# A change to a kernel

A Trainium2 kernel in raw Bass. Each change is traced through the code before it is run; then its result is given, and at the end why.

## The inputs

From the reference program:

~~~python
D_MODEL = 2048
BATCH = 1
SEQ = 512
DEPTH = 2
HEAD_DIM = 64
MIX_WIDTH = D_MODEL // 4
BRANCH_W = MIX_WIDTH // 2
N_HEADS = BRANCH_W // HEAD_DIM
N_IN_PARTS = 8
ROPE_THETA = 10000.0
DIL_PAIRS = ((128, 1), (512, 4), (2048, 16))
DIL_STEPS = 128
MOBA_BLOCK = 256
MOBA_TOPK = 3
DIFF_HEAD_DIM = HEAD_DIM // 2
Q_BLOCK = 128
RMS_EPS = 1e-6
N_ODD = DEPTH // 2
DEPTH_2 = 1
D_MIX = D_MODEL
D_A = D_MIX // 4
D_B = D_MIX // 4
D_C = D_MIX // 4
D_D = D_MIX // 4
GDN_HEAD_DIM = 128
GDN_HEADS = D_A // GDN_HEAD_DIM
GDN_CONV = 4
GDN_CHUNK = 64
GDN_CHUNK_LOG2 = 6
LRU_BLOCKS = 8
LRU_BLOCK_DIM = D_B // LRU_BLOCKS
LRU_CONV = 4
LRU_C = 8.0
SGU_GROUPS = 4
SGU_GROUP_DIM = D_C // SGU_GROUPS
SGU_CHUNK = 128
SCONV_WIDTH = 3
D_FF = (D_MODEL * 11) // 4
FFN_CONV = 3
IN_SIZES = (D_A, D_A, D_A, D_A, GDN_HEADS, GDN_HEADS, D_B, D_B, 2 * D_C, D_D, D_D, D_D)
N_IN = 4 * D_A + 2 * GDN_HEADS + 2 * D_B + 2 * D_C + 3 * D_D
EPS = 1e-6
_drawn_inputs = setup_inputs
def setup_inputs(seed=0):
    out = dict(first_inputs(seed))
    for name, value in second_inputs(seed + 1).items():
        if name != "x":
            out[name + "_2"] = value
    return out
def setup_inputs(seed=0):
    import zlib
    import numpy as np
    out = dict(_drawn_inputs(seed))
    spreads = {}
    factors = {'diff_lam': 3.224,
     'diff_subln_g': 6.403,
     'lru_ba_2': 64.0,
     'lru_bx_2': 33.249,
     'sgu_ln_b_2': 22.615,
     'ffn_conv_b_2': 6.853,
     'lru_conv_b_2': 3.219}
    for name, (base, spread) in spreads.items():
        noise = np.random.default_rng([zlib.crc32(name.encode()), seed]).standard_normal(out[name].shape)
        drawn = base * np.exp(spread * noise) if base else spread * noise
        out[name] = __import__('jax').numpy.asarray(drawn.astype(out[name].dtype))
    for name, factor in factors.items():
        out[name] = (out[name] * factor).astype(out[name].dtype)
    return out
~~~

## The kernel

This version passes the check below. Parts that the changes do not touch are left out, as marked.

~~~python
from contextlib import ExitStack
import numpy as np
import concourse.bass as bass
from concourse import mybir
F32 = mybir.dt.float32
F32R = mybir.dt.float32r
ALU = mybir.AluOpType
ACT = mybir.ActivationFunctionType
AX = mybir.AxisListType.X
P128 = 128
D = 2048
S = 512
KT = D // P128
# ... lines 14 to 31 left out
U_QKVZ = U_SC + 4 * M2_QUADS["sc"]
U_WO2 = U_QKVZ + 4 * M2_QUADS["qkvz"]
# ... lines 34 to 68 left out
    same = (p // 64) == (f // 64)
# ... lines 70 to 100 left out
        self.eng, self.sem, self.n, self.loop = eng, sem, 0, None
# ... lines 102 to 108 left out
        i, start, per, first = self.loop
        return i * per + (self.n - first * per)
    def enter(self, i, per, first=0):
        self.loop = (i, self.n, per, first)
    def leave(self, trips):
        _, start, per, _ = self.loop
# ... lines 115 to 132 left out
def two_blocks_kernel(nc, weights, x_in, params, consts, w_ba, alog_dt, lam_rows, sgu_rows, sgu_wsT,
                      lru_wa, lru_wx, out):
    ctx = ExitStack()
    with ctx:
        sems = {}
        def sem(name):
            if name not in sems:
                sems[name] = ctx.enter_context(nc.semaphore(name))
            return sems[name]
# ... lines 142 to 160 left out
        top.at = (top.at + 511) // 512 * 512
        rstd = top.take("rstd", [128, S])
        ROOT_AT = top.at
# ... lines 164 to 171 left out
        H0 = top.at
# ... lines 173 to 175 left out
        ident, ones = head_c[:, 0:128], head_c[:, 128:256]
# ... lines 177 to 218 left out
        conv_out = wconv.take("conv_out", [128, 8, S])
        inv_t = wconv.take("inv_t", [128, 2, S])
        k_be = nc.alloc_sbuf_tensor_at("k_be", [128, 4, S], F32, offset=proj_end)
        w_t = nc.alloc_sbuf_tensor_at("w_t", [128, 4, S], F32, offset=proj_end)
        n_pow = nc.alloc_sbuf_tensor_at("n_pow", [128, 2, S], F32, offset=proj_end + 16 * S)
        nt_pow = nc.alloc_sbuf_tensor_at("nt_pow", [128, 2, S], F32, offset=proj_end + 24 * S)
        N_STATES = 4
        state = nc.alloc_sbuf_tensor_at("state", [128, N_STATES, S], F32, offset=proj_end + 16 * S)
        state_g = nc.alloc_sbuf_tensor_at("state_g", [128, S], F32, offset=ROOT_AT)
        v_new = nc.alloc_sbuf_tensor_at("v_new", [128, 3, 256], F32, offset=proj_end + 32 * S)
# ... lines 229 to 235 stand in the diff
        ba_tok = gs0[:, 128:160]
        beta, gate, g_tmp, exp_g, be, kgs = (gs0[:, 160 + 16 * k:176 + 16 * k] for k in range(6))
        g_sums = gs0[:, 256:320]
# ... lines 239 to 243 left out
        ba_parts = nc.alloc_sbuf_tensor_at("ba_parts", [128, KT, 16], F32R, offset=X0 + 8192 - 1024)
        y2 = nc.alloc_sbuf_tensor_at("y2", [128, 16, S], F32, offset=W0)
        y_acc = nc.alloc_sbuf_tensor_at("y_acc", [128, 16, S], F32, offset=X0)
# ... lines 247 to 263 left out
        ps = ctx.enter_context(nc.psum_tensor("ps", [128, 8, 512], F32))
# ... lines 265 to 269 left out
        PARTS = (0, 1, 2, 4, 5, 6, 3, 7)
        def weight_unit(n):
            for u0 in U_L:
                if u0 <= n < u0 + U_IN:
                    i = n - u0
                    place, half = (i % 2, i // 2) if i < 4 else (i // 2, i % 2)
                    part = PARTS[place]
# ... lines 277 to 299 left out
        def qk_rows(l, n, m):
            r, size = (64 * m, 64) if l == 0 else (64 * (n % 2) + 32 * m, 32)
            return slice(r, r + size)
# ... lines 303 to 313 left out
        Q_T, KEY_T, V_T, Z_T = 8, 0, 4, 12
        sc_sq = conv_out[:, 4:8, :]
        F_DECAY, F_KK, F_KQ, F_P, F_INV, F_K, F_Q, F_W, F_U = 1, 2, 3, 4, 5, 14, 15, 16, 17
        C_BETA, C_QN, C_N, C_PT, C_V, C_K, C_Q, C_W, C_U = 1, 2, 3, 4, 8, 10, 11, 12, 13
# ... lines 318 to 323 stand in the diff
        def par(name, at=0, n=1):
            c = PARAM[name]
            return params_sb[:, c + at:c + at + n]
# ... lines 327 to 331 left out
        w_used = sem("w_used")
# ... lines 333 to 346 left out
        full = {b: sem(f"bank{b}_full") for b in range(4, 8)}
        read = {b: sem(f"bank{b}_read") for b in range(4, 8)}
# ... lines 349 to 355 left out
        def _(sp):
# ... lines 357 to 366 left out
            for n in range(2, U_M2):
                sp.wait_ge(w_ready, n + 1)
                sp.dma_start(raw[:, n % 2, :], weights[weight_unit(n)]).then_inc(raw_landed[n % 2], 16)
                for l in range(2):
                    if n in (U_L[l] + 18, U_L[l] + 19):
                        first = 2 * (n - U_L[l] - 18)
                        sp.wait_ge(w_used, U_L[l] + U_IN + 1)
# ... lines 374 to 382 left out
            for s in range(4):
                sp.wait_ge(w_ready, U_WO2 + s + 1)
                sp.dma_start(raw[:, s % 2, :], weights[U_WO2 + s // 2 + 2 * (s % 2)]).then_inc(raw_landed[s % 2], 16)
# ... lines 386 to 402 left out
        def _(pool):
# ... lines 404 to 451 left out
            pool.memset(gate_x[:, :, :], 0.0).then_inc(sem("zeroed"), 1)
            pool.wait_ge(sem("zeroed"), 1)
# ... lines 454 to 468 left out
                           consts[:, CONST["gdn_masks"]:CONST["gdn_masks"] + 256]).then_inc(sem("mix_c_landed"), 16)
            pool.dma_start(ba_raw, w_ba).then_inc(sem("mix_c_landed"), 16)
            for j in range(2):
# ... lines 472 to 479 stand in the diff
                pool.dma_start(X[:, 4 * k:4 * k + 4, :], x_spill[:, 4 * k:4 * k + 4, :]).then_inc(sem("x_back"), 16)
            add_squares(4, range(14))
            pool.wait_ge(sem("sq_summed"), 6)
# ... lines 483 to 489 left out
            pool.memset(y_acc[:, :, :], 0.0).then_inc(sem("zeroed"), 1)
            pool.wait_ge(w_used, N_UNITS - U_DOWN - U_DOWN + 1)
# ... lines 492 to 507 left out
        def _(pe):
            pe.nop().then_inc(w_used, 1)
# ... lines 510 to 517 left out
            def project_unit(u0, g0, i, s, h0, opening=False, beat=None, between=None, spare=None,
# ... lines 519 to 529 left out
                for k in range(8):
# ... lines 531 to 540 left out
                    if k == 7:
                        mm.then_inc(w_used, 1)
# ... lines 543 to 683 left out
            def project_out(l, beat):
# ... lines 685 to 693 left out
                for q in range(4):
                    u = U_L[l] + U_IN + q
                    pe.wait_ge(w_ready, u + 3)
                    for j in range(4):
# ... lines 698 to 705 left out
                        else:
                            mm.then_inc(w_used, 1)
# ... lines 708 to 769 left out
            def l2_sums():
                for n in range(2):
                    pe.wait_ge(sem("l2_sq"), 4 * n + 4)
                    for t in range(4):
                        mm = pe.matmul(ps[32 * t:32 * t + 32, 6 + n, :], ones[:, 0:32], conv_out[:, 4 * n + t, :], start=True, stop=True)
                    mm.then_inc(sem("l2_sums"), 1)
            def turn_l2():
                for n in range(2):
                    pe.wait_ge(sem("l2_rows"), n + 1)
                    for c in range(4):
                        x = slice(128 * c, 128 * c + 128)
                        mm = turn(ps[:, 6 + n, x], conv_out[:, 4 * n, x])
# ... lines 782 to 788 left out
                mm.then_inc(sem("ba_turned"), 1)
            def sum_gates():
                pe.wait_ge(sem("gate_ready"), 1)
# ... lines 792 to 804 stand in the diff
                        r = slice(64 * j, 64 * j + 64)
                        mm = pe.matmul(o[r, 64 * c:64 * c + 64], v[r, 8 * i + c:8 * i + c + 1].broadcast_to([64, 64]), ident[r, r],
                                       start=True, stop=True)
                return mm
            def products(o, a, b, i):
                for c in range(8):
                    for j in range(2):
                        r = slice(64 * j, 64 * j + 64)
                        mm = pe.matmul(o[r, 64 * c:64 * c + 64], tokens_at(a, i, c)[:, r], tokens_at(b, i, c)[:, r],
                                       start=True, stop=True)
                return mm
            def turn_blocks(b, base, i, half):
                for c in range(4 * half, 4 * half + 4):
                    mm = turn(ps[:, b, 128 * (c % 4):128 * (c % 4) + 128], tokens_at(base, i, c))
                mm.then_inc(full[b], 1)
            def delta_rule(beat):
# ... lines 821 to 824 left out
                for i in range(2):
                    spread(ps[:, 4 + i, :], g_sums, i).then_inc(full[4 + i], 1)
# ... lines 827 to 831 left out
                for i in range(2):
                    pe.wait_ge(read[4 + i], F_KK - 1)
                    products(ps[:, 4 + i, :], KEY_T, KEY_T, i).then_inc(full[4 + i], 1)
                pe.wait_ge(sem("rows_ready"), 1)
                for i in range(2):
                    spread(ps[:, 6 + i, :], b_row, i).then_inc(full[6 + i], 1)
                yield from beat.until(92)
                for i in range(2):
                    pe.wait_ge(read[6 + i], C_QN - 1)
                    spread(ps[:, 6 + i, :], l2_q, i).then_inc(full[6 + i], 1)
                for i in range(2):
                    pe.wait_ge(read[4 + i], F_KQ - 1)
                    products(ps[:, 4 + i, :], KEY_T, Q_T, i).then_inc(full[4 + i], 1)
                yield from beat.until(95)
                for i in range(2):
                    pe.wait_ge(read[4 + i], F_KK)
                    pe.wait_ge(read[6 + i], C_N - 1)
                    for c in range(8):
                        x = slice(64 * c, 64 * c + 64)
                        for j in range(2):
                            r = slice(64 * j, 64 * j + 64)
                            mm = pe.matmul(ps[r, 6 + i, x], nt_pow[r, i, x], ident[r, r], start=True, stop=True)
# ... lines 854 to 874 stand in the diff
                yield from beat.until(118)
                for half in range(2):
                    pe.wait_ge(read[6 + half], C_K - 1)
                    turn_blocks(6 + half, KEY_T, 0, half)
                for half in range(2):
                    pe.wait_ge(read[4 + half], F_K - 1)
                    turn_blocks(4 + half, KEY_T, 1, half)
                for i, (b0, use) in enumerate(((6, C_Q), (4, F_Q))):
                    yield from beat.until(121)
                    for j in range(2):
                        pe.wait_ge(read[b0 + j], use - 1)
                    for c in range(8):
                        for j in range(2):
                            r = slice(64 * j, 64 * j + 64)
                            mm = pe.matmul(ps[:, b0 + j, 64 * c:64 * c + 64], q_row[r, 8 * i + c:8 * i + c + 1].broadcast_to([64, 128]),
                                           ident[r, r], start=True, stop=True)
                            if c == 7:
                                mm.then_inc(full[b0 + j], 1)
                for i, (b0, use) in enumerate(((6, C_W), (4, F_W))):
                    yield from beat.until(123)
                    for j in range(2):
                        pe.wait_ge(read[b0 + j], use - 1)
                        pe.wait_ge(read[4 + j], F_INV + 8)
                        pe.wait_ge(sem("k_taken"), 2 * i + j + 1)
                    for c in range(8):
                        for j in range(2):
# ... lines 901 to 903 left out
                            if c == 7:
                                mm.then_inc(full[b0 + j], 1)
                for i, (b0, use) in enumerate(((6, C_U), (4, F_U))):
                    yield from beat.until(125)
                    for c in range(8):
                        if c % 4 == 0:
                            pe.wait_ge(read[b0 + c // 4], use - 1)
                        for j in range(2):
                            r = slice(64 * j, 64 * j + 64)
                            mm = pe.matmul(ps[r, b0 + c // 4, 128 * (c % 4):128 * (c % 4) + 128], inv_t[r, i, 64 * c:64 * c + 64],
                                           tokens_at(V_T, i, c)[r, :], start=True, stop=True)
                        if c % 4 == 3:
                            mm.then_inc(full[b0 + c // 4], 1)
                yield from beat.until(127)
                for b in range(4, 8):
                    pe.wait_ge(read[b], F_U if b < 6 else C_U)
                add_to_state(0)
            def add_to_state(c):
                for i in range(2):
                    for j in range(2):
                        r = slice(64 * j, 64 * j + 64)
                        v = v_new[r, c % 3, 128 * i:128 * i + 128] if c else tokens_at(V_T, i, 0)[r, :]
                        mm = pe.matmul(ps[:, 5 + j, 128 * i:128 * i + 128], tokens_at(KEY_T, i, c)[r, :], v, start=True, stop=True)
                mm.then_inc(sem("state_add"), 1)
            beat = Beats()
            beat.along(delta_rule(beat))
            for n in range(4):
                for s in range(4):
                    project_unit(U_QKVZ, G_QKVZ, n, s, 32, beat=beat)
                    if (n, s) == (0, 3):
                        pe.wait_ge(sem("lo_part"), 2)
                        for k in range(KT):
                            pe.matmul(ps[0:16, 4, :], ba_parts[:, k, :], h_hi[:, k, :], start=(k == 0), stop=False)
                            mm = pe.matmul(ps[0:16, 4, :], ba_parts[:, k, :], h_lo[:, k, :], start=False, stop=(k == KT - 1))
# ... lines 938 to 940 left out
                        group_norm(2, sc_sq)
                    if (n, s) == (1, 1):
                        turn_ba()
# ... lines 944 to 961 stand in the diff
                o = ps[:, 2 * g + j, :]
                pe.matmul(o, w_hi[:, s % 2, w], h_hi[:, t, :], start=(n == 0), stop=False)
                pe.matmul(o, w_hi[:, s % 2, w], h_lo[:, t, :], start=False, stop=False)
                return pe.matmul(o, w_lo[:, s % 2, w], h_hi[:, t, :], start=False, stop=(n == 15))
            def first_unit_y(n, j):
                if (n, j) == (0, 0):
                    pe.wait_ge(w_ready, U_WO2 + 3)
# ... lines 969 to 972 left out
                if (n, j) == (7, 1):
                    mm.then_inc(w_used, 1)
            for c in range(1, 8):
                x = slice(64 * c, 64 * c + 64)
# ... lines 977 to 1005 stand in the diff
                pe.wait_ge(sem("gdn_sq"), 4)
                for h in range(4):
                    mm = pe.matmul(ps[32 * h:32 * h + 32, 4, :], ones[:, 0:32], conv_out[:, h, :], start=True, stop=True)
                mm.then_inc(sem("gdn_sums"), 1)
# ... lines 1010 to 1016 stand in the diff
                pe.wait_ge(w_ready, U_WO2 + s + 3)
                if s == 1:
                    pe.wait_ge(bank_free, G_WO2 + 1 + 1)
                    pe.wait_ge(sem("o_taken"), 4)
                for n in range(8 * half, 8 * half + 8):
# ... lines 1022 to 1024 left out
                    if n % 8 == 7:
                        mm.then_inc(w_used, 1)
# ... lines 1027 to 1030 left out
            def project_y(i, s):
                g, half = s // 2, s % 2
                pe.wait_ge(w_ready, U_WO2 + 4 * i + s + 3)
# ... lines 1034 to 1045 left out
                mm.then_inc(w_used, 1)
            def project_y_halves():
                pe.wait_ge(w_ready, U_WO2 + 12 + 2 + 3)
# ... lines 1049 to 1059 left out
                mm.then_inc(w_used, 1)
            def project_y_last():
                pe.wait_ge(w_ready, U_WO2 + 12 + 3 + 3)
                for half, cols in enumerate((H1, H2)):
                    for j in range(2):
# ... lines 1065 to 1073 left out
                        mm.then_inc(w_used if half and j else sem("y_tile"), 1)
# ... lines 1075 to 1093 left out
            def ffn_k_tile(s, t, bank, cols=slice(0, S)):
# ... lines 1095 to 1102 left out
                if t % 8 == 7:
                    mm.then_inc(w_used, 1)
# ... lines 1105 to 1127 left out
            def ffn_up(u, g):
                for s in range(8):
# ... lines 1130 to 1141 left out
                    mm.then_inc(w_used, 1)
# ... lines 1143 to 1215 left out
        def _(act):
# ... lines 1217 to 1479 left out
            for n in range(3):
                for s in range(4):
# ... lines 1482 to 1492 left out
                    if (n, s) == (2, 0):
                        act.wait_ge(sem("mix_c_landed"), 16 * 17)
                        A(ba_parts[:, :, 0:8], ba_raw.rearrange("p (k n) -> p k n", n=8), ACT.Copy).then_inc(sem("hi_part"), 1)
# ... lines 1496 to 1506 left out
            def l2_squares(n):
                act.wait_ge(sem("qkv_silu"), 4 * n + 4)
                for t in range(4 * n, 4 * n + 4):
                    A(conv_out[:, t, :], proj[:, (Q_T, KEY_T)[n] + t % 4, PAD:], ACT.Square).then_inc(sem("l2_sq"), 1)
            def take_l2_rows():
                for n in range(2):
                    act.wait_ge(sem("l2_sums"), n + 1)
                    A(conv_out[:, 4 * n, :], ps[:, 6 + n, :], ACT.Copy).then_inc(sem("l2_rows"), 1)
# ... lines 1515 to 1524 left out
            def take_n():
                for i in range(2):
# ... lines 1527 to 1539 stand in the diff
                        act.wait_ge(full[b0 + j], use)
                        A(w_t[:, 2 * i + j, :], ps[:, b0 + j, :], ACT.Copy).then_inc(read[b0 + j], 1)
                for i, (b0, use) in enumerate(((6, C_U), (4, F_U))):
                    for half in range(2):
                        act.wait_ge(full[b0 + half], use)
                        A(proj[:, V_T + i + 2 * half, PAD:], ps[:, b0 + half, :], ACT.Copy).then_inc(read[b0 + half], 1)
# ... lines 1546 to 1596 left out
            act.wait_ge(w_used, U_WO2 + 1)
            act.wait_ge(sem("group_normed"), 3)
            def round_y2(tiles):
# ... lines 1600 to 1616 stand in the diff
            take_o(1)
            act.wait_ge(bank_free, G_WO2 + 2)
            A(proj[:, Z_T:Z_T + 4, PAD:], proj[:, Z_T:Z_T + 4, PAD:], ACT.Silu).then_inc(sem("z_silu"), 1)
            take_o(2)
            take_o(3)
            act.wait_ge(sem("o_taken"), 4)
            for h in range(4):
                A(conv_out[:, h, :], gdn_o[:, h, :], ACT.Square).then_inc(sem("gdn_sq"), 1)
            step_hi(U_WO2, U_WO2 // 2, 1)
            act.wait_ge(sem("gdn_sums"), 1)
            A(conv_out[:, 4, :], ps[:, 4, :], ACT.Sqrt, bias=eps_c, scale=1.0 / GDN_D).then_inc(sem("gdn_root"), 1)
# ... lines 1628 to 1630 left out
            step_hi(U_WO2, U_WO2 // 2, 2)
# ... lines 1632 to 1640 left out
            A(w_hi_ahead[:, :], raw[:, 1, :], ACT.Copy).then_inc(w_hi_ready, 1)
# ... lines 1642 to 1659 left out
            act.wait_ge(w_used, U_WO2 + 16 + 1)
# ... lines 1661 to 1677 left out
            def round_values(seg, b, par_):
                act.wait_ge(sem("f_gated"), seg * 2 + (b + 1))
                A(f_hi[:, par_, 2 * b:2 * b + 2, :], f_val[:, :, :], ACT.Copy).then_inc(sem("f_hi_ready"), 1)
# ... lines 1681 to 1686 left out
            for t in range(4, KT):
# ... lines 1688 to 1691 left out
                if t == 10:
                    act.wait_ge(raw_landed[1], ((U_FFN + 3) // 2 + 1) * 16)
                    A(w_hi[:, 1, :], raw[:, 1, :], ACT.Copy).then_inc(w_hi_ready, 1)
# ... lines 1695 to 1716 left out
            def step_hi_end(n):
                slot = n % 2
                act.wait_ge(raw_landed[slot], (N_UNITS // 2) * 16)
                act.wait_ge(w_used, N_UNITS - 8 + 1)
                A(w_hi_end[:, slot, :], raw[:, slot, :], ACT.Copy).then_inc(w_hi_ready, 1)
# ... lines 1722 to 1740 left out
            for k in range(2):
                act.wait_ge(sem("end_sum"), k + 1)
                A(y_acc[:, 2 * k:2 * k + 2, H2], ps[:, 4 + 2 * k:6 + 2 * k, H1], ACT.Copy).then_inc(sem("out_act"), 1)
        @block.vector
        def _(dve):
# ... lines 1746 to 1783 left out
            def rope(l, beat):
                for n, t in enumerate(ROPED[l]):
# ... lines 1786 to 1790 left out
                    part = rotated[:, n % 4, :]
# ... lines 1792 to 2073 left out
            dve.wait_ge(sem("zeroed"), 1)
# ... lines 2075 to 2135 left out
            for n in range(3):
                for s in range(4):
# ... lines 2138 to 2145 left out
                    if (n, s) == (1, 0):
                        for tt in range(4):
                            dve.wait_ge(sem("sgu_turned"), tt + 1)
# ... lines 2149 to 2163 left out
                    if (n, s) == (2, 0):
                        dve.wait_ge(sem("hi_part"), 2)
                        V.tensor_tensor(ba_parts[:, :, 8:16], ba_raw.rearrange("p (k n) -> p k n", n=8),
                                        ba_parts[:, :, 0:8].bitcast(F32), ALU.subtract).then_inc(sem("lo_part"), 1)
# ... lines 2168 to 2219 left out
            def take_sums():
# ... lines 2221 to 2223 left out
                V.tensor_tensor(kgs, g_sums[:, 16:32], g_sums[:, 0:16], ALU.subtract).then_inc(sem("kgs_log"), 1)
# ... lines 2225 to 2229 left out
            def decay_logs():
                for i in range(2):
                    dve.wait_ge(full[4 + i], F_DECAY)
                    V.tensor_tensor(b64(decay[:, i, :]), b64(ps[:, 4 + i, :]), bc(g_sums[:, 8 * i:8 * i + 8], 64), ALU.subtract)\
                     .then_inc(read[4 + i], 1)
                for i in range(2):
                    dve.wait_ge(read[4 + i], F_DECAY)
# ... lines 2237 to 2247 left out
            def first_powers():
# ... lines 2249 to 2252 left out
                for i in range(2):
                    dve.wait_ge(full[6 + i], C_BETA)
                    V.tensor_tensor(nt_pow[:, i, :], decay[:, i, :], ps[:, 6 + i, :], ALU.mult).then_inc(read[6 + i], 1)
                for i in range(2):
                    dve.wait_ge(read[6 + i], C_BETA)
                    ins = V.tensor_tensor(b64(nt_pow[:, i, :]), b64(nt_pow[:, i, :]), bm(strict64, 8), ALU.mult)
                order.link(ins)
                for i in range(2):
                    dve.wait_ge(full[4 + i], F_KK)
                    V.tensor_tensor(nt_pow[:, i, :], nt_pow[:, i, :], ps[:, 4 + i, :], ALU.mult).then_inc(read[4 + i], 1)
                for i in range(2):
                    dve.wait_ge(read[4 + i], F_KK)
                    V.tensor_tensor(b64(inv_t[:, i, :]), b64(nt_pow[:, i, :]), bm(ident64, 8), ALU.add).then_inc(sem("inv_ready"), 1)
            def first_attn():
                for i in range(2):
                    dve.wait_ge(full[6 + i], C_QN)
                    V.tensor_tensor(attn_t[:, i, :], decay[:, i, :], ps[:, 6 + i, :], ALU.mult).then_inc(read[6 + i], 1)
                for i in range(2):
                    dve.wait_ge(read[6 + i], C_QN)
# ... lines 2272 to 2280 stand in the diff
                    dve.wait_ge(full[6 + 1], C_V + i)
                    V.tensor_tensor(b128(proj[:, V_T + i + 2 * half, PAD:]), b128(ps[:, 6 + half, :]),
                                    bc(beta[:, 8 * i + 4 * half:8 * i + 4 * half + 4], 128), ALU.mult).then_inc(read[6 + half], 1)
            def take_k(i):
                b0, use = ((6, C_K), (4, F_K))[i]
                for half in range(2):
                    dve.wait_ge(full[b0], use)
                    dve.wait_ge(full[b0 + 1], use)
                    cols = slice(8 * i + 4 * half, 8 * i + 4 * half + 4)
                    V.tensor_tensor(b128(k_be[:, 2 * i + half, :]), b128(ps[:, b0 + half, :]), bc(be[:, cols], 128), ALU.mult)\
                     .then_inc(sem("k_taken"), 1)
                    V.tensor_tensor(b128(proj[:, KEY_T + i + 2 * half, PAD:]), b128(ps[:, b0 + half, :]), bc(kgs[:, cols], 128), ALU.mult)\
                     .then_inc(read[b0 + half], 1)
            def scale_q(i):
                b0, use = ((6, C_Q), (4, F_Q))[i]
                for j in range(2):
                    dve.wait_ge(full[b0 + j], use)
                    q = proj[:, Q_T + i:Q_T + i + 3:2, PAD:].rearrange("p f (c n) -> p f c n", n=128)[:, :, :, 64 * j:64 * j + 64]
                    V.tensor_tensor(q, q, ps[:, b0 + j, :].rearrange("p (f c n) -> p f c n", f=2, n=64), ALU.mult)\
                     .then_inc(read[b0 + j], 1)
            def take_pair(u, s, tile0):
                dve.wait_ge(w_used, u + s + 1 + 1)
# ... lines 2303 to 2305 left out
            for n in range(4):
                for s in range(4):
# ... lines 2308 to 2361 left out
                    if (n, s) == (3, 2):
# ... lines 2363 to 2366 left out
                        take_k(1)
                        dve.wait_ge(sem("rows_ready"), 2)
                        scale_q(0)
                        scale_q(1)
                    if (n, s) == (3, 3):
                        dve.wait_ge(sem("state_add"), 1)
                        V.tensor_copy(state[:, 1, :].rearrange("p (j n) -> p j n", j=2), ps[:, 5:7, 0:256])\
                         .then_inc(sem("state_ready"), 1)
            def low_y(n):
                t = Y_ORDER[n]
                dve.wait_ge(h_hi_ready, 48 + n + 1)
                V.tensor_tensor(h_lo[:, t, :], Y[:, t, :], h_hi[:, t, :].bitcast(F32), ALU.subtract).then_inc(h_ready, 1)
            low_y(0)
            for c in range(1, 8):
                dve.wait_ge(sem("w_state"), c)
                if c >= 3:
# ... lines 2383 to 2389 stand in the diff
                                               state[:, c % N_STATES, :].rearrange("p (h n) -> p h n", h=4),
                                               bc(g_last[:, c:32:8], 128), ALU.mult))
                    dve.wait_ge(sem("state_add"), c + 1)
                    V.tensor_tensor(state[:, (c + 1) % N_STATES, :].rearrange("p (j n) -> p j n", j=2),
                                    state_g[:, :].rearrange("p (j n) -> p j n", j=2), ps[:, 5:7, 0:256], ALU.add)\
                     .then_inc(sem("state_ready"), 1)
                low_y(c)
                if c in (2, 3):
                    dve.wait_ge(w_used, U_WO2 + 1)
                    ins = V.tensor_tensor(proj[:, Z_T + c, PAD:PAD + S], ps[:, c, :], rstd[:, :], ALU.mult)
                    if c == 3:
                        ins.then_inc(bank_free, 1)
            step_lo(U_WO2, 0)
            for n in range(8, 12):
                low_y(n)
            step_lo(U_WO2, 1)
            dve.wait_ge(sem("gdn_root"), 1)
            V.reciprocal(conv_out[:, 4, :], conv_out[:, 4, :]).then_inc(sem("gdn_factor"), 1)
            dve.wait_ge(sem("z_silu"), 1)
            for h in range(4):
                dve.wait_ge(sem("gdn_rows"), h + 1)
                order.link(V.scalar_tensor_tensor(out=Y[:, h, :], in0=gdn_o[:, h, :], scalar=par("gdn_norm"),
# ... lines 2412 to 2416 left out
            for s in range(2, 4):
                step_lo(U_WO2, s)
                dve.wait_ge(w_used, U_WO2 + s + 2)
                V.tensor_copy(y2[:, 2 * s - 4:2 * s - 2, :], ps[:, 2 * s - 4:2 * s - 2, :]).then_inc(bank_free, 1)
            def y_quad(i):
                for s in range(4):
                    step_lo(U_WO2 + 4 * i, s)
                    if s % 2:
                        dve.wait_ge(w_used, U_WO2 + 4 * i + s + 1 + 1)
# ... lines 2426 to 2428 left out
            for s in range(4):
                step_lo(U_WO2 + 12, s)
                if s == 1:
                    dve.wait_ge(w_used, U_WO2 + 12 + s + 1 + 1)
# ... lines 2433 to 2436 left out
            V.tensor_tensor(w_lo_ahead[:, :], raw[:, 1, :], w_hi_ahead[:, :].bitcast(F32), ALU.subtract).then_inc(w_ready, 1)
# ... lines 2438 to 2493 left out
            def ffn_take(u, s, c):
                dve.wait_ge(w_used, u + s + 1 + 1)
# ... lines 2496 to 2498 left out
            def ffn_take_first(s, bank, dst):
                dve.wait_ge(w_used, U_FFN + s + 1 + 1)
# ... lines 2501 to 2516 left out
            def ffn_split(seg, b, par_):
# ... lines 2518 to 2520 left out
                V.tensor_tensor(f_lo[:, par_, 2 * b:2 * b + 2, :], f_val[:, :, :],
                                f_hi[:, par_, 2 * b:2 * b + 2, :].bitcast(F32), ALU.subtract).then_inc(f_ready, 1)
# ... lines 2523 to 2530 left out
            def ffn_down(u, seg, before):
                for q in range(4):
# ... lines 2533 to 2537 left out
                    for j in range(4):
                        if j < 3:
                            dve.wait_ge(down_tile, seg * 12 + (3 * q + j + 1))
                        else:
                            dve.wait_ge(w_used, u + q + 1 + 1)
# ... lines 2543 to 2568 left out
            ffn_take_first(5, 4, hid)
            step_lo(U_FFN, 7)
            ffn_group(0, 1, 0, 0)
# ... lines 2572 to 2578 stand in the diff
                    u = U_FFN + 8 + 12 * e + 24 * i
                    ffn_up(u, 2 * i + (1 + e), 1 - e)
                    ffn_down(u + 8, 2 * i + e, before=(2 * i + (1 + e), 1 - e))
                order.leave((SEGS - 1) // 2)
            def step_lo_end(n):
                dve.wait_ge(w_hi_ready, n + 1)
                V.tensor_tensor(w_lo_end[:, n % 2, :], raw[:, n % 2, :], w_hi_end[:, n % 2, :].bitcast(F32),
                                ALU.subtract).then_inc(w_ready, 1)
# ... lines 2587 to 2685 left out
~~~

## The check

Each version is built for the chip and then run in the instruction-level simulator with its race detector on. The run must end, and the outputs must be finite and agree with the reference within bounds. A version can fail by a data race, a semaphore race, a deadlock, NaN or inf, wrong values, a read of memory that it has not written, or a refusal by the build. The simulator fills memory that was never written with NaN and refuses most reads of bytes that still belong to an earlier tile.

## Change 1, to the kernel above

~~~diff
--- before.py
+++ after.py
@@ -229,7 +229,6 @@
         decay = nc.alloc_sbuf_tensor_at("decay", [128, 2, S], F32, offset=(W0 + 12 * (PAD + S) * 4 + 31) // 32 * 32)
         attn_t = nc.alloc_sbuf_tensor_at("attn_t", [128, 2, S], F32, offset=SQUARES_AT)
         gdn_o = nc.alloc_sbuf_tensor_at("gdn_o", [128, 4, S], F32, offset=H0)
-        attn_z = nc.alloc_sbuf_tensor_at("attn_z", [128, 4, S], F32, offset=H0 + 4 * KT * S)
         gs0 = nc.alloc_sbuf_tensor_at("gdn_small", [128, 1024], F32, offset=X0)
         gdn_c = nc.alloc_sbuf_tensor_at("gdn_c", [128, 6, 128], F32, offset=X0 + 4096)
         ba_raw = gs0[:, 0:128]
@@ -318,6 +317,10 @@
         def tokens_at(base, i, c):
             return proj[:, base + i + 2 * (c // 4), PAD + 128 * (c % 4):PAD + 128 * (c % 4) + 128]
         GDN_D = 128
+        def chunks(t, f):
+            return t[:, :, :].rearrange("p i (c f n) -> p f (i c) n", f=2, n=64)[:, f, :, :]
+        def woven_bank(b):
+            return ps[:, b, :].rearrange("p (c n) -> p c n", n=64)
         x1 = nc.dram_tensor("x1", (128, KT, S), F32, kind="Internal").ap()
         x_spill = nc.dram_tensor("x_spill", (128, KT, S), F32, kind="Internal").ap()
         x_spill2 = nc.dram_tensor("x_spill2", (128, KT, S), F32, kind="Internal").ap()
@@ -472,8 +475,6 @@
                 pool.dma_start(alog_sb[64 * j:64 * j + 64, :].rearrange("p (k h) -> p k h", k=2),
                                alog_dt.rearrange("(k h) -> k h", k=2)[:, 2 * j:2 * j + 2].partition_broadcast(64))\
                  .then_inc(sem("mix_c_landed"), 16)
-            pool.wait_ge(w_used, U_WO2 + 1)
-            pool.memset(attn_z[:, :, :], 0.0).then_inc(sem("zeroed"), 1)
             pool.wait_ge(h_ready, 64)
             pool.wait_ge(sem("x_spilled"), 128)
             for k in range(4):
@@ -792,13 +793,21 @@
                 for k in range(4):
                     mm = pe.matmul(ps[:, 4, 16 * k:16 * k + 16], gdn_c[:, k, :], gate, start=True, stop=True)
                 mm.then_inc(sem("g_summed"), 1)
-            def packed(o, lhs, rhs):
-                for c in range(8):
-                    x = slice(64 * c, 64 * c + 64)
-                    for j in range(2):
-                        r = slice(64 * j, 64 * j + 64)
-                        mm = pe.matmul(o[r, x], lhs[r, x], rhs[r, x], start=True, stop=True)
-                return mm
+            def woven(b, i, c):
+                return ps[:, b + c % 2, 256 * i + 64 * (c // 2):256 * i + 64 * (c // 2) + 64]
+            def packed(b, lhs, rhs, cross, add=False):
+                for i in range(2):
+                    for c in range(0, 8, 2):
+                        for part in range(1 + add):
+                            for f in range(2):
+                                x = slice(64 * (c + f), 64 * (c + f) + 64)
+                                for j in range(2):
+                                    r = slice(64 * j, 64 * j + 64)
+                                    to = 64 * (j ^ f) if cross else 64 * j
+                                    mm = pe.matmul(woven(b, i, c + f)[to:to + 64, :], ident[r, r] if part else lhs[r, i, x],
+                                                   rhs[r, i, x], start=(part == 0), stop=(part == add))
+                                if (i, c, part) == (1, 6, add):
+                                    mm.then_inc(full[b + f], 1)
             def spread(o, v, i):
                 for c in range(8):
                     for j in range(2):
@@ -854,21 +863,21 @@
                     mm.then_inc(full[6 + i], 1)
                 for it in range(5):
                     yield from beat.until(97 + 4 * it)
-                    for i in range(2):
-                        pe.wait_ge(read[6 + i], C_PT + it - 1)
-                        pe.wait_ge(read[4 + i], F_P + 2 * it - 1)
-                        packed(ps[:, 4 + i, :], nt_pow[:, i, :], n_pow[:, i, :]).then_inc(full[4 + i], 1)
-                        if it < 4:
-                            packed(ps[:, 6 + i, :], n_pow[:, i, :], nt_pow[:, i, :]).then_inc(full[6 + i], 1)
+                    for f in range(2):
+                        pe.wait_ge(read[6 + f], C_PT + it - 1)
+                        pe.wait_ge(read[4 + f], F_P + 2 * it - 1)
+                    packed(4, nt_pow, n_pow, it > 0)
+                    if it < 4:
+                        packed(6, n_pow, nt_pow, it > 0)
                     if it == 4:
                         pe.wait_ge(sem("qkv_silu"), 12)
                         for half in range(2):
                             turn_blocks(6 + half, V_T, 0, half)
                     yield from beat.until(99 + 4 * it)
-                    for i in range(2):
-                        pe.wait_ge(sem("inv_ready"), i + 1)
-                        pe.wait_ge(read[4 + i], F_INV + 2 * it - 1)
-                        packed(ps[:, 4 + i, :], n_pow[:, i, :], inv_t[:, i, :]).then_inc(full[4 + i], 1)
+                    pe.wait_ge(sem("inv_ready"), 2)
+                    for f in range(2):
+                        pe.wait_ge(read[4 + f], F_INV + 2 * it - 1)
+                    packed(4, n_pow, inv_t, it < 4, it < 4)
                 for half in range(2):
                     pe.wait_ge(read[6 + half], C_V)
                     turn_blocks(6 + half, V_T, 1, half)
@@ -944,18 +953,22 @@
                     if (n, s) == (1, 3):
                         pe.wait_ge(sem("ba_tok"), 1)
                         pe.wait_ge(sem("group_root"), 3)
-            def scan_output(c, h):
+            def scan_output(c, i):
                 if c >= 4:
                     pe.wait_ge(sem("o_taken"), c // 2 - 1)
-                hs = slice(128 * h, 128 * h + 128)
-                o = ps[:, 3 if c // 2 % 2 else 7, 128 * h + 64 * (c % 2):128 * h + 64 * (c % 2) + 64]
-                a = attn_z[:, h, 64 * c:64 * c + 64]
-                if c == 0:
-                    pe.matmul(o, tokens_at(V_T, h % 2, 0), a, start=True, stop=True).then_inc(sem("o_done"), 1)
-                    return
-                pe.matmul(o, v_new[:, c % 3, 128 * (h % 2):128 * (h % 2) + 128], a, start=True, stop=False)
-                pe.matmul(o, state[:, c % N_STATES, hs], tokens_at(Q_T, h % 2, c)[:, 64 * (h // 2):64 * (h // 2) + 64],
-                          start=False, stop=True).then_inc(sem("o_done"), 1)
+                at = 128 * i + 64 * (c % 2)
+                o = [ps[:, 2 + j, at:at + 64] if c // 2 % 2 else ps[:, 6 + j, at:at + 64] for j in range(2)]
+                for j in range(2):
+                    r = slice(64 * j, 64 * j + 64)
+                    v = v_new[r, c % 3, 128 * i:128 * i + 128] if c else tokens_at(V_T, i, 0)[r, :]
+                    mm = pe.matmul(o[j], v, attn_t[r, i, 64 * c:64 * c + 64], start=True, stop=(c == 0))
+                    if c == 0:
+                        mm.then_inc(sem("o_done"), 1)
+                if c:
+                    for j in range(2):
+                        h = 2 * j + i
+                        pe.matmul(o[j], state[:, c % N_STATES, 128 * h:128 * h + 128], tokens_at(Q_T, i, c)[:, 64 * j:64 * j + 64],
+                                  start=False, stop=True).then_inc(sem("o_done"), 1)
             def y_mm(s, g, n, j):
                 t = Y_ORDER[n]
                 w = slice(t % 8 * 256 + j * 128, t % 8 * 256 + j * 128 + 128)
@@ -977,29 +990,25 @@
                 pe.wait_ge(sem("state_ready"), c)
                 for i in range(2):
                     for j in range(2):
-                        mm = pe.matmul(ps[64 * j:64 * j + 64, 4, 128 * i:128 * i + 128], w_t[:, 2 * i + j, x],
+                        mm = pe.matmul(ps[64 * j:64 * j + 64, 5, 128 * i:128 * i + 128], w_t[:, 2 * i + j, x],
                                        state[:, c % N_STATES, 128 * (2 * j + i):128 * (2 * j + i) + 128], start=True, stop=True)
                 mm.then_inc(sem("w_state"), 1)
-                if c == 2:
-                    pe.wait_ge(sem("attn_spread"), 2)
                 if c == 4:
                     pe.wait_ge(bank_free, G_WO2 + 2)
                 if c >= 2:
-                    for h in range(2):
-                        scan_output(c - 2, h)
+                    scan_output(c - 2, 0)
                 first_unit_y(c - 1, 0)
                 if c < 7:
                     pe.wait_ge(sem("v_new_ready"), c)
                     add_to_state(c)
                 if c >= 2:
-                    for h in range(2, 4):
-                        scan_output(c - 2, h)
+                    scan_output(c - 2, 1)
                 first_unit_y(c - 1, 1)
-            for h in range(4):
-                scan_output(6, h)
+            for i in range(2):
+                scan_output(6, i)
             pe.wait_ge(sem("v_new_ready"), 7)
-            for h in range(4):
-                scan_output(7, h)
+            for i in range(2):
+                scan_output(7, i)
             for j in range(2):
                 first_unit_y(7, j)
             def norm_sums_o():
@@ -1010,7 +1019,8 @@
             def norm_rows_o():
                 pe.wait_ge(sem("gdn_factor"), 1)
                 for h in range(4):
-                    pe.matmul(ps[:, 4 + h, :], ident[:, 32 * h:32 * h + 1].broadcast_to([128, 128]), conv_out[:, 4, :],
+                    r = slice(32 * h, 32 * h + 32)
+                    pe.matmul(ps[:, 4 + h, :], ident[r, 32 * h:32 * h + 1].broadcast_to([32, 128]), conv_out[r, 4, :],
                               start=True, stop=True).then_inc(sem("gdn_rows"), 1)
             for s in range(1, 4):
                 half, g = s // 2, s % 2
@@ -1527,13 +1537,14 @@
                     act.wait_ge(full[6 + i], C_N)
                     A(n_pow[:, i, :], ps[:, 6 + i, :], ACT.Copy).then_inc(read[6 + i], 1)
             def take_powers(it):
-                for i in range(2):
-                    act.wait_ge(full[4 + i], F_P + 2 * it)
+                for f in range(2):
+                    act.wait_ge(full[4 + f], F_P + 2 * it)
                     if it < 4:
-                        act.wait_ge(full[6 + i], C_PT + it)
-                    A(n_pow[:, i, :], ps[:, 4 + i, :], ACT.Copy).then_inc(read[4 + i], 1)
-                    if it < 4:
-                        A(nt_pow[:, i, :], ps[:, 6 + i, :], ACT.Copy).then_inc(read[6 + i], 1)
+                        act.wait_ge(full[6 + f], C_PT + it)
+                    A(chunks(n_pow, f), woven_bank(4 + f), ACT.Copy).then_inc(read[4 + f], 1)
+                if it < 4:
+                    for f in range(2):
+                        A(chunks(nt_pow, f), woven_bank(6 + f), ACT.Copy).then_inc(read[6 + f], 1)
             def take_w_and_u():
                 for i, (b0, use) in enumerate(((6, C_W), (4, F_W))):
                     for j in range(2):
@@ -1600,17 +1611,14 @@
                 for t in tiles:
                     A(h_hi[:, t, :], Y[:, t, :], ACT.Copy).then_inc(h_hi_ready, 1)
             round_y2(range(8, 10))
-            act.wait_ge(sem("zeroed"), 2)
-            for j in range(2):
-                r = slice(64 * j, 64 * j + 64)
-                A(attn_z[r, 2 * j:2 * j + 2, :], attn_t[r, :, :], ACT.Copy).then_inc(sem("attn_spread"), 1)
             round_y2(range(10, 16))
             round_y2(range(4, 6))
             act.wait_ge(sem("o_done"), 8)
             def take_o(tt):
                 act.wait_ge(sem("o_done"), 8 * tt + 8)
-                A(gdn_o[:, :, 128 * tt:128 * tt + 128], ps[:, 3 if tt % 2 else 7, :].rearrange("p (h n) -> p h n", h=4),
-                  ACT.Copy).then_inc(sem("o_taken"), 1)
+                o = ps[:, 2:4, 0:256] if tt % 2 else ps[:, 6:8, 0:256]
+                A(gdn_o[:, :, 128 * tt:128 * tt + 128].rearrange("p (j i) n -> p j i n", i=2),
+                  o.rearrange("p j (i n) -> p j i n", i=2), ACT.Copy).then_inc(sem("o_taken"), 1)
             take_o(0)
             round_y2(range(6, 8))
             step_hi(U_WO2, U_WO2 // 2, 0)
@@ -2272,9 +2280,12 @@
                     dve.wait_ge(full[4 + i], F_KQ)
                     V.tensor_tensor(attn_t[:, i, :], attn_t[:, i, :], ps[:, 4 + i, :], ALU.mult).then_inc(read[4 + i], 1)
             def add_power(it):
-                for i in range(2):
-                    dve.wait_ge(full[4 + i], F_INV + 2 * it)
-                    V.tensor_tensor(inv_t[:, i, :], inv_t[:, i, :], ps[:, 4 + i, :], ALU.add).then_inc(read[4 + i], 1)
+                for f in range(2):
+                    dve.wait_ge(full[4 + f], F_INV + 2 * it)
+                    if it < 4:
+                        V.tensor_copy(chunks(inv_t, f), woven_bank(4 + f)).then_inc(read[4 + f], 1)
+                    else:
+                        V.tensor_tensor(chunks(inv_t, f), chunks(inv_t, f), woven_bank(4 + f), ALU.add).then_inc(read[4 + f], 1)
             def take_v(i):
                 for half in range(2):
                     dve.wait_ge(full[6 + 0], C_V + i)
@@ -2383,7 +2394,7 @@
                     dve.wait_ge(sem("o_done"), 4 * (c - 2))
                 V.tensor_tensor(v_new[:, c % 3, :].rearrange("p (i n) -> p i n", i=2),
                                 proj[:, V_T + 2 * (c // 4):V_T + 2 * (c // 4) + 2, PAD + 128 * (c % 4):PAD + 128 * (c % 4) + 128],
-                                ps[:, 4, 0:256].rearrange("p (i n) -> p i n", i=2), ALU.subtract).then_inc(sem("v_new_ready"), 1)
+                                ps[:, 5, 0:256].rearrange("p (i n) -> p i n", i=2), ALU.subtract).then_inc(sem("v_new_ready"), 1)
                 if c < 7:
                     dve.wait_ge(sem("state_ready"), c)
                     order.link(V.tensor_tensor(state_g[:, :].rearrange("p (h n) -> p h n", h=4),
@@ -2572,7 +2583,7 @@
             ffn_take_first(7, 2, hid_b)
             step_lo(U_FFN + 8, 0)
             ffn_group(0, 1, 1, 0, hid=hid_b)
-            dve.wait_ge(sem("zeroed"), 3)
+            dve.wait_ge(sem("zeroed"), 2)
             with dve.Fori(0, (SEGS - 1) // 2) as i:
                 order.enter(i, 2 * PER_SEG)
                 for e in range(2):
~~~

### Trace

**1. Hunks in order.**
- `attn_z` (SBUF, [128,4,S]) is removed.
- `chunks` and `woven_bank` are new views over [128,2,S] tensors and a PSUM bank.
- On Pool, the wait `w_used, U_WO2 + 1` and the memset of `attn_z` go, one `zeroed` increment less.
- `packed` now writes two banks split by chunk parity, with optional half crossing and identity accumulation. It touches banks 4 to 7 and `full[4..7]`.
- The five-step power loop calls it with new waits.
- `scan_output(c, i)` reads `attn_t` directly and writes banks 2+j or 6+j, columns 0:256, incrementing `o_done`.
- The scan loop moves the `w_state` product to bank 5 and drops the `attn_spread` wait.
- `norm_rows_o` contracts over 32 rows.
- `take_powers` and `add_power` use the woven views.
- The ACT copies into `attn_z` go; `take_o` reads banks 2:4 or 6:8.
- The DVE `v_new` read moves to bank 5; the last `zeroed` wait goes 3 to 2.

**2. `zeroed` count.** The memsets left are `gate_x` (1) and `y_acc` (2). DVE waits 1, and later 2. Only ACT waited on the removed value, and that wait goes too. `attn_spread` loses both its producer and its waiter. The following Pool reload still waits `h_ready, 64` and `x_spilled, 128`. This closes.

**3. Half crossing in `packed`.** Does an odd chunk end in the right half?
- At `it = 0` the power call has `cross = False`, so N² is straight. The inverse call has `cross = True`, so output for f = 1 goes to `64 * (j ^ 1)`: odd chunks of `inv_t` are swapped.
- At `it = 1` the power is crossed, so odd `n_pow` and `nt_pow` are swapped, matching `inv_t`. The inverse comes back straight.
- At `it = 2` the power is straight, `inv_t` straight going to swapped. At `it = 3` both are swapped, and the inverse returns straight.
- At `it = 4` the power is straight, and the inverse is uncrossed with the DVE add.

Each product multiplies halves of one head pair, and the end is straight. It closes.

**4. Accumulation bits in `packed`.** With `add`, the order for one chunk pair is part 0 for f = 0, 1 and both j, then part 1. Every `start=True` on a bank and half is followed by its own `start=False` before that half's next start. The Trainium skill says the clearing covers the bank times the quadrants written, so j = 0 and j = 1, in different halves, do not disturb each other. This closes.

**5. Semaphores and buffer reuse of the powers.** Each `packed` gives one increment to `full[b]` and one to `full[b+1]` at `(i, c, part) == (1, 6, add)`, the same number per bank as before.
- ACT copies `chunks(n_pow, 0)` after `full[4]` and `full[6]`. PE may still be reading chunk 7 of `n_pow`, which is odd; the copy writes even chunks only. The f = 1 copy waits `full[5]` and `full[7]`.
- `nt_pow` copies come after all four waits.
- The inverse call waits `read[4 + f] >= F_INV + 2*it - 1`, which is the n_pow copy. The next power call waits `read[4 + f] >= F_P + 2*(it+1) - 1`, which equals F_INV + 2·it, the DVE copy into `inv_t`.
- DVE's f = 0 write touches even chunks, and PE's remaining read after `full[4]` is chunk 7.

All closed.

**6. `norm_rows_o`.** `ident[r, 32h]` is one on row 32h only, so the 32-row product picks row 32h of `conv_out[:, 4]`. Four row tiles write four different banks 4 to 7. Closed.

**7. `w_state` in bank 5.** `add_to_state` writes `ps[:, 5 + j, 128 * i:128 * i + 128]`, so j = 0 occupies bank 5, columns 0:256, the same bytes as the new `w_state` product. Is there an order?
- PE waits `state_ready >= c` before the `w_state` product, and DVE increments that only after reading `ps[:, 5:7, 0:256]`.
- DVE reads bank 5 into `v_new` and increments `v_new_ready`; PE waits `v_new_ready >= c` before `add_to_state(c)`.

Bank 5 is a clean alternation.

**8. Output banks against the state banks.** `scan_output` for even `c // 2` writes `ps[:, 6 + j, at:at + 64]`, with `at = 128*i + 64*(c%2)`: bank 6 for j = 0, bank 7 for j = 1. `add_to_state`, which the diff does not touch, writes bank 6 for j = 1, columns 0:256. Before the change the even outputs were in bank 7 alone. Do the two uses of bank 6 meet in time?

Trip c = 2:
- `state_ready >= 2`, so DVE has read banks 5 and 6 of the previous add.
- `w_state` goes to bank 5; `scan_output(0, 0)` writes bank 6, columns 0:64.
- `first_unit_y(1, 0)`, then the wait `v_new_ready >= 2`.
- `add_to_state(2)` writes bank 6, columns 0:256, with `start=True`, and its last matmul raises `state_add` to 3. This destroys the chunk 0, head 0 output at columns 0:64, which `take_o(0)` has not read: `take_o(0)` needs `o_done >= 8`, and at most 2 increments exist.
- `scan_output(0, 1)` follows at once. `if c >= 4` guards its only wait, so for c = 0 there is none. It writes bank 6, columns 128:192.

Meanwhile DVE does `dve.wait_ge(sem("state_add"), c + 1)` with c + 1 = 3 and reads `ps[:, 5:7, 0:256]`, which includes bank 6, columns 128:192. PE's next wait on `state_ready, 3` stands only at the head of trip 3, after `scan_output(0, 1)`. So the PE write and the DVE read of the same bytes have no ordering edge.

**9. Consequence on the chip rules.** The Trainium skill says a TensorE write and a VectorE read on one bank and quadrant at once is a collision error, even at disjoint columns. Here the bytes are the same too. Trip 3 repeats it: `scan_output(1, 0)` writes bank 6, columns 64:128, after `state_ready, 3`; `add_to_state(3)` overwrites it; `scan_output(1, 1)` at columns 192:256 again runs beside DVE's read after `state_add, 4`.

**10. The reader on ACT.** `take_o(0)` reads `ps[:, 6:8, 0:256]` after `o_done >= 8`, reached at the end of trip 3. Trip 4 runs `add_to_state(4)` into bank 6 with waits on `state_ready` and `v_new_ready` only. `scan_output(2, ...)` uses banks 2 and 3 and has no `o_taken` wait that orders the add: `c // 2 - 1` is first tested at c = 4, in trip 6. ACT's read and PE's write are a second unordered pair.

**11. Banks 2 and 3.** Odd pairs first write them in trip 4 behind `bank_free, G_WO2 + 2`, after DVE has taken `ps[:, 2]` and `ps[:, 3]`. Reuse is otherwise guarded by `o_taken`. This place closes.

**12. Weighing.** The power rewrite, counts and bank 5 hold. Bank 6 is shared by `add_to_state` and the even outputs. The unordered PE write against DVE's read at trip 2 exists on every schedule and is met first by the race detector; the lost chunk 0 output would also give wrong values, but only visible at the end. The forecast is a data race on PSUM bank 6.

Verdict before the run: it fails with a data race (chance of passing: 3 in 100).

### Result

The version failed with a data race.

~~~text
PsumBankConflict: PSUM bank conflict (core 0): PE WRITE(ps) and the earlier PE WRITE(ps) both use PSUM bank 6, partitions 0-31, and nothing orders them: the earlier instruction is PE instruction #5586 and engine PE is only synchronized with PE instructions through #5585. PSUM collision: two Tensor Engine matmuls from different row tiles (stationary operands at SBUF partitions 0 and 64, tiling mode 64x128) write the same PSUM bank quadrant (partitions 0-127 and 0-127) without ordering. The PE array runs different row tiles of one tiling mode concurrently; on trn2 this is NRT error 1004 (PSUM_COLLISION) at 4 or more fp32 columns per matmul and silently wrong sums at 1-2 columns.
Prior Instruction I-7349 :  PE Matmult out=[dt.float32@ps_set+3072:[[4096, 128], [1, 64]]] in=[dt.float32@attn_t_100_set:[[1024, 64], [1, 64]], dt.float32@proj_61_set+2068:[[8256, 64], [1, 128]]] start_tensor_calc=True stop_tensor_calc=True tile_size=(64, 128) tile_position=(0, 0)  update:S[o_done]++1
Current Instruction I-7357 :  PE Matmult out=[dt.float32@ps_set+3072:[[4096, 128], [1, 128]]] in=[dt.float32@v_new_98_set+49664:[[768, 64], [1, 128]], dt.float32@proj_61_set+528644:[[8256, 64], [1, 128]]] start_tensor_calc=True stop_tensor_calc=True tile_size=(64, 128) tile_position=(64, 0) 
~~~

## Trying a fix

Step 8 found it: I-7349 is `scan_output(0, 0)` with j = 0 in bank 6, row tile 0, and I-7357 is `add_to_state(2)` with j = 1, row tile 64. The state sums must leave bank 6; banks 4 and 5 are free for them, so their writes and both readers move.

~~~diff
--- before.py
+++ after.py
@@ -933,5 +933,5 @@
                         r = slice(64 * j, 64 * j + 64)
                         v = v_new[r, c % 3, 128 * i:128 * i + 128] if c else tokens_at(V_T, i, 0)[r, :]
-                        mm = pe.matmul(ps[:, 5 + j, 128 * i:128 * i + 128], tokens_at(KEY_T, i, c)[r, :], v, start=True, stop=True)
+                        mm = pe.matmul(ps[:, 4 + j, 128 * i:128 * i + 128], tokens_at(KEY_T, i, c)[r, :], v, start=True, stop=True)
                 mm.then_inc(sem("state_add"), 1)
             beat = Beats()
@@ -2382,5 +2382,5 @@
                     if (n, s) == (3, 3):
                         dve.wait_ge(sem("state_add"), 1)
-                        V.tensor_copy(state[:, 1, :].rearrange("p (j n) -> p j n", j=2), ps[:, 5:7, 0:256])\
+                        V.tensor_copy(state[:, 1, :].rearrange("p (j n) -> p j n", j=2), ps[:, 4:6, 0:256])\
                          .then_inc(sem("state_ready"), 1)
             def low_y(n):
@@ -2403,5 +2403,5 @@
                     dve.wait_ge(sem("state_add"), c + 1)
                     V.tensor_tensor(state[:, (c + 1) % N_STATES, :].rearrange("p (j n) -> p j n", j=2),
-                                    state_g[:, :].rearrange("p (j n) -> p j n", j=2), ps[:, 5:7, 0:256], ALU.add)\
+                                    state_g[:, :].rearrange("p (j n) -> p j n", j=2), ps[:, 4:6, 0:256], ALU.add)\
                      .then_inc(sem("state_ready"), 1)
                 low_y(c)
~~~

The state sums then use banks 4 and 5, and the outputs 6 and 7 or 2 and 3. Bank 5 still alternates with the `w_state` product through `v_new_ready` and `state_ready`. `add_to_state(0)` already waits for `read[4]`, and `norm_sums_o` writes bank 4 after `state_ready` has reached 7. No count changes. The remaining risk is a left-out line that uses bank 4 or reuses the bytes of `attn_t`, now read until the scan ends. Chance of passing: 88 in 100.

The patched version passed the check.

The run confirms that the bank 6 conflict is gone and that the check finds no second fault behind it; the patched version was not run on a chip. The patch cures the fault and gives up no overlap and no part of the change. The cause's "must leave bank 6" is too strong: by the printed lines, the even outputs could have moved to banks 4 and 7 instead, which no run tests. The forecast's risk over left-out lines did not come true.

## Why change 1 failed

The rule is in the message and in the Trainium skill's PSUM page: different row tiles of one tiling mode may not write the same 32-partition quadrant of one bank at the same time, and software must order them.

Before the change, outputs went to banks 3 and 7 and `attn_z` made them full-row products, so the same `5 + j` line shared no bank with them.

A chip would be at risk wherever two such writes run at once: the message gives error 1004 at 4 or more fp32 columns, and these two matmuls have 64 and 128.

The trace in hindsight. The forecast of a data race on bank 6 was right. Step 8 decided it: it put both writes of the message in bank 6, but read them as a plain overwrite and did not see that they come from different row tiles.

Step 12 is false: "PE write against DVE's read at trip 2 ... is met first by the race detector". The detector stopped at PE against PE, before that read was reported. Step 10's "waits on `state_ready` and `v_new_ready` only" leaves out trip 4's printed `bank_free` wait; DVE raises that without waiting for `take_o(0)`, so the step's conclusion stands.

The DVE pair of step 8 and the ACT pair of step 10 follow from the printed code, but no run shows them. The patched version has neither: the state add and its DVE reads use banks 4 and 5, while `take_o` reads 2:4 and 6:8.

To carry over. When a full-row matmul is split into 64-row halves, or an output moves to another PSUM bank, list for each bank and quadrant the row tile and tiling mode of every matmul that writes it and require a wait or an explicit drain that covers the earlier write wherever two row tiles of one tiling mode meet in one quadrant. Row tiles that write different quadrants of a bank, as the two halves in `packed` do, need none. Program order on the Tensor Engine is not enough there.
